# A change to a kernel

A Trainium2 kernel in Tile. Each change is traced through the code before it is run; then its result is given, and at the end why.

## The inputs

From the reference program:

~~~python
D_MODEL = 2048
BATCH = 1
SEQ = 512
DEPTH = 1
N_META = 16
CONV_W = D_MODEL // 2
N_CONV_GROUPS = 16
CONV_K = 3
RWKV_W = D_MODEL // 2
HEAD_N = 64
N_RWKV_HEADS = RWKV_W // HEAD_N
DECAY_LORA = 96
AAA_LORA = 96
GATE_LORA = 256
D_FF = 5632
FFN_K = 3
RMS_EPS = 1e-6
GN_EPS = 64e-5
DECAY_SCALE = math.exp(-0.5)
CONV_COLS = 3 * CONV_W
RWKV_COLS = 3 * RWKV_W + DECAY_LORA + AAA_LORA + GATE_LORA
IN_COLS = CONV_COLS + RWKV_COLS
kernel_name = "hymba_conv_rwkv7_hybrid_layer"
_drawn_inputs = setup_inputs
def setup_inputs(seed: int = 0) -> dict:
    key = jax.random.key(seed)
    ks = jax.random.split(key, 24)
    f32 = jnp.float32
    nrm = lambda k, shape, s: jax.random.normal(k, shape, f32) * s
    d = D_MODEL
    return {
        "x": nrm(ks[0], (BATCH, SEQ, d), 1.0),
        "meta_tokens": nrm(ks[1], (N_META, d), 1.0),
        "g_pre_mix": 1.0 + nrm(ks[2], (d,), 0.05),
        "w_in": nrm(ks[3], (d, IN_COLS), d ** -0.5),
        "conv_w": nrm(ks[4], (CONV_K, CONV_W), CONV_K ** -0.5),
        "mu_rwkv": jax.random.uniform(ks[5], (RWKV_COLS,), f32, 0.1, 0.9),
        "w_decay_up": nrm(ks[6], (DECAY_LORA, RWKV_W), 0.1 * DECAY_LORA ** -0.5),
        "w0": nrm(ks[7], (RWKV_W,), 0.5) - 0.5,
        "a_up": nrm(ks[8], (AAA_LORA, RWKV_W), 0.1 * AAA_LORA ** -0.5),
        "a0": nrm(ks[9], (RWKV_W,), 0.1),
        "g_up": nrm(ks[10], (GATE_LORA, RWKV_W), GATE_LORA ** -0.5),
        "k_k": 0.85 + nrm(ks[11], (RWKV_W,), 0.05),
        "k_a": 1.0 + nrm(ks[12], (RWKV_W,), 0.05),
        "r_k": nrm(ks[13], (N_RWKV_HEADS, HEAD_N), 0.1),
        "ln_x_w": 1.0 + nrm(ks[14], (RWKV_W,), 0.05),
        "ln_x_b": nrm(ks[15], (RWKV_W,), 0.02),
        "w_out": nrm(ks[16], (CONV_W + RWKV_W, d), (CONV_W + RWKV_W) ** -0.5),
        "g_post_mix": 1.0 + nrm(ks[17], (d,), 0.05),
        "g_pre_ffn": 1.0 + nrm(ks[18], (d,), 0.05),
        "w_gate_up": nrm(ks[19], (d, 2 * D_FF), d ** -0.5),
        "conv_ffn": nrm(ks[20], (FFN_K, D_FF), FFN_K ** -0.5),
        "w_down": nrm(ks[21], (D_FF, d), D_FF ** -0.5),
        "g_post_ffn": 1.0 + nrm(ks[22], (d,), 0.05),
    }
def setup_inputs(seed=0):
    import zlib
    import numpy as np
    out = dict(_drawn_inputs(seed))
    spreads = {}
    factors = {'w_decay_up': 8.0,
     'a_up': 3.415,
     'a0': 2.672,
     'k_k': 8.0,
     'ln_x_w': 3.116,
     'ln_x_b': 7.673}
    for name, (base, spread) in spreads.items():
        noise = np.random.default_rng([zlib.crc32(name.encode()), seed]).standard_normal(out[name].shape)
        drawn = base * np.exp(spread * noise) if base else spread * noise
        out[name] = __import__('jax').numpy.asarray(drawn.astype(out[name].dtype))
    for name, factor in factors.items():
        out[name] = (out[name] * factor).astype(out[name].dtype)
    return out
~~~

## The kernel

This version passes the check below.

~~~python
import math
import concourse.bass as bass
import concourse.tile as tile
from concourse import mybir
F32 = mybir.dt.float32
F32R = mybir.dt.float32r
AF = mybir.ActivationFunctionType
ALU = mybir.AluOpType
AX = mybir.AxisListType
PSUM = bass.MemoryType.PSUM
DRAM = bass.MemoryType.DRAM
D = 2048
SEQ = 512
META = 16
L = SEQ + META
KT = D // 128
CW = 1024
NP = 8
C = 32
NC = 17
LP = NC * C
T0 = META - 2
TY = L - T0
FF = 5632
NF = FF // 128
GF = 4
NG = NF // GF
EPS = 1e-6
GN_EPS = 64e-5
DS = math.exp(-0.5)
COLS = {}
NCOL = 0
for _n, _w in (("g_pre", KT), ("mu", 28), ("w0", NP), ("a0", NP), ("k_k", NP), ("k_a", NP), ("r_k", NP),
               ("lnw", NP), ("lnb", NP), ("conv_w", 3 * NP), ("g_post", KT), ("g_ffn", KT),
               ("conv_ffn", 3 * NF), ("g_post_ffn", KT)):
    COLS[_n] = NCOL
    NCOL += _w
T_WD, T_AD, T_GD, T_K, T_R, T_V, T_CC, T_CH, T_CB = 0, 1, 2, 4, 12, 20, 28, 36, 44
NT_IN = 52
KORD = (0, 1, 2, 3, 4, 5, 6, 8, 9, 10, 11, 12, 13, 14, 15, 7)
HP = 2000
D1, D2, D3 = 1.8, 1.92, 2.05
LAG, LATE, RELAX = 7, 6, 0
FP = ((0, 4, 8), (0, 2, 4, 8, 10))
RQ = 2
FP_ = 3
UV = 1
NS = 3.42
F3 = 0.8
PZ, MP = 512, 0
RB, WB = 3, 3
XB, N1, N2, N4, N5 = 12, 10, 5, 5, 20
PD1, PD2, PD3 = 4.19, 14.27, 1.82
ND, SD, ID, FC, LD, PO = 8.0, 19.28, 33.8, 0.68, 4.5, 7.0
def hymba(tc, I, out, ysp=None):
    nc = tc.nc
    V, S, G, PE, SP = nc.vector, nc.scalar, nc.gpsimd, nc.tensor, nc.sync
    from contextlib import ExitStack
    ctx = ExitStack()
    cp = ctx.enter_context(tc.tile_pool(name="cp", bufs=1))
    ap = ctx.enter_context(tc.tile_pool(name="ap", bufs=1))
    wp = ctx.enter_context(tc.tile_pool(name="wp", bufs=2))
    mp = ctx.enter_context(tc.tile_pool(name="mp", bufs=2, space=PSUM))
    dp = ctx.enter_context(tc.tile_pool(name="dp", bufs=1, space=DRAM))
    par = cp.tile([128, NCOL], F32, name="par")
    SP.dma_start(par, I["par"])
    cst = cp.tile([128, 256 + 64 + 32 + LP], F32, name="cst")
    z0 = cp.tile([128, 1], F32, name="z0")
    V.memset(z0, 0.0)
    S.activation(out=z0, in_=z0, func=AF.Copy, scale=1.0)
    ones = cst[:, 0:128]
    blk = cst[:, 128:256]
    gmask = cst[:, 256:320]
    amask = cst[:, 320:352]
    smask = cst[:, 352:352 + LP]
    omu = cp.tile([128, 28 + NP], F32, name="omu")
    V.tensor_scalar(out=omu[:, :28], in0=par[:, COLS["mu"]:COLS["mu"] + 28], scalar1=-1.0, scalar2=1.0,
                    op0=ALU.mult, op1=ALU.add)
    V.tensor_scalar(out=omu[:, 28:], in0=par[:, COLS["k_a"]:COLS["k_a"] + NP], scalar1=-1.0, scalar2=1.0,
                    op0=ALU.mult, op1=ALU.add)
    def pc(n, i):
        return par[:, COLS[n] + i:COLS[n] + i + 1]
    if ysp is None:
        ysp = dp.tile([KT, 128, TY], F32, name="ysp")
    def wload(src, into=None):
        raw = wp.tile([128, 512], F32, name="raw", bufs=RB)
        SP.dma_start(raw, src)
        hi, lo = into or (wp.tile([128, 512], F32R, name="whi", bufs=WB), wp.tile([128, 512], F32R, name="wlo", bufs=WB))
        S.copy(hi, raw)
        V.tensor_tensor(out=lo, in0=raw, in1=hi.bitcast(F32), op=ALU.subtract)
        return hi, lo
    def gemm(src, mov, spans, first=None, into=None, kept=None, parts=1):
        for ku in range(KT // 4):
            if kept is not None:
                hi, lo = kept[ku]
            else:
                hi, lo = wload(src[ku], into and into[ku]) if ku or first is None else first
            for k4 in range(4):
                k = ku * 4 + k4
                ws = slice(k4 * 128, k4 * 128 + 128)
                xh, xl = mov[k]
                for pi, (w, x) in enumerate(((hi, xh), (hi, xl), (lo, xh))):
                    for o, a, b in spans:
                        PE.matmul(o, w[:, ws], x[:, a:b], start=(k == 0 and pi == 0),
                                  stop=(k == KT - 1 and pi == 2))
                    if pi == 2 or parts == 3:
                        yield
    def run(g):
        for _ in g:
            pass
    def split(x, hi, lo, scale=None):
        if scale is None:
            S.copy(hi, x)
            V.tensor_tensor(out=lo, in0=x, in1=hi.bitcast(F32), op=ALU.subtract)
        else:
            S.activation(out=hi, in_=x, func=AF.Copy, scale=scale)
            V.scalar_tensor_tensor(out=lo, in0=x, scalar=scale, in1=hi.bitcast(F32), op0=ALU.mult, op1=ALU.subtract)
    def a_tiles(k, n):
        hi = ap.tile([128, L], F32R, name=f"ahi{k}")
        lo = ap.tile([128, L], F32R, name=f"alo{k}")
        return hi[:, :n], lo[:, :n]
    def rsqrt_guess(m, r, q):
        S.activation(out=r, in_=m, func=AF.Abs_reciprocal_sqrt)
        S.activation(out=q, in_=r, func=AF.Square)
        V.tensor_tensor(out=q, in0=m, in1=q, op=ALU.mult)
    def rms(ss, r, m, q, psp, tag, pb=2):
        n = r.shape[-1]
        ps = psp.tile([128, 512], F32, name="psn", tag=tag, bufs=pb)[:, :n]
        for i, x in enumerate(ss):
            PE.matmul(ps, ones, x, start=(i == 0), stop=(i == len(ss) - 1))
        V.tensor_scalar(out=m, in0=ps, scalar1=1.0 / D, scalar2=EPS, op0=ALU.mult, op1=ALU.add)
        rsqrt_guess(m, r, q)
        V.tensor_scalar(out=q, in0=q, scalar1=-0.5, scalar2=1.5, op0=ALU.mult, op1=ALU.add)
        V.tensor_tensor(out=r, in0=r, in1=q, op=ALU.mult)
    HL = ((0, 264), (264, 528))
    HY = ((0, 258), (258, TY))
    with tc.tile_pool(name="p1", bufs=1) as p1, tc.tile_pool(name="aux", bufs=2, space=PSUM) as aux, \
            tc.tile_pool(name="st", bufs=2, space=PSUM) as stp, tc.manual_schedule(engines={mybir.EngineType.PE}):
        SUV = []
        for i in range(3):
            t = p1.tile([128, 2, 2, 64], F32, name=f"SUV{i}")
            G.memset(t, 0.0)
            SUV.append(t)
        AT = p1.tile([128, 2, NC, C], F32, name="AT")
        xs = []
        ss = []
        for k in range(KT):
            xr = p1.tile([128, LP], F32, name="krv"[k % 3], bufs=2)[:, :L]
            SP.dma_start(xr, I["xT"][k])
            if k == 2:
                SP.dma_start(cst, I["cst"])
            if k == 0:
                first = wload(I["w_in"][0][0])
            hi, lo = a_tiles(k, L)
            split(xr, hi, lo, pc("g_pre", k))
            xs.append((hi, lo))
            sq = p1.tile([128, LP], F32, name=("sg", "al", "t1", "t2", "t3", "Pi")[k if k < 2 else 2 + k % 4])[:, :L]
            S.activation(out=sq, in_=xr, func=AF.Square)
            if k < 2:
                ss.append(sq)
            else:
                (G, V)[k % 2].tensor_tensor(out=ss[k % 2], in0=ss[k % 2], in1=sq, op=ALU.add)
        norm1 = []
        def inproj(t, halves, into=None):
            ps = mp.tile([128, 2, 512], F32, name="mps")
            yield from gemm(I["w_in"][t], xs, [(ps[:, i, :b - a], a, b) for i, (a, b) in enumerate(halves)],
                            first if t == 0 else None, into, None, 1 if t in (T_WD, T_AD) else FP_)
            return ps
        def evac(ps, t0, o, halves):
            rstd = norm1[0]
            if halves[0][1] - halves[0][0] == halves[1][1] - halves[1][0]:
                n = halves[0][1] - halves[0][0]
                a = halves[0][0]
                V.tensor_tensor(out=o[:, a - t0:a - t0 + 2 * n].rearrange("p (a b) -> p a b", a=2),
                                in0=ps[:, :, :n], in1=rstd[:, a:a + 2 * n].rearrange("p (a b) -> p a b", a=2),
                                op=ALU.mult)
            else:
                for i, (a, b) in enumerate(halves):
                    V.tensor_tensor(out=o[:, a - t0:b - t0], in0=ps[:, i, :b - a], in1=rstd[:, a:b], op=ALU.mult)
        def shift(ps, mi, o):
            z = p1.tile([128, L], F32, name="z", bufs=2)
            evac(ps, 0, z, HL)
            zm = p1.tile([128, L + 1], F32, name="zm")
            G.memset(zm[:, 0:1], 0.0)
            S.activation(out=zm[:, 1:], in_=z, func=AF.Copy, scale=pc("mu", mi))
            V.scalar_tensor_tensor(out=o, in0=z, scalar=omu[:, mi:mi + 1], in1=zm[:, :L], op0=ALU.mult, op1=ALU.add)
        def shifted(t, o):
            shift((yield from inproj(t, HL)), t, o)
        blkr = p1.tile([128, 128], F32R, name="blkr")
        V.tensor_copy(blkr, blk)
        def parts(x, hi, lo):
            split(x[:, :L], hi[:, :L], lo[:, :L])
            return hi, lo
        def blocksum(x):
            for a, b in HL:
                yield a, b, auxmm([(blkr, x[0]), (blkr, x[1])], a, b)
        def rtile(name):
            return p1.tile([128, LP], F32R, name=name)
        def auxmm(terms, a, b):
            ps = aux.tile([128, 512], F32, name="aux")
            for i, (w, x) in enumerate(terms):
                PE.matmul(ps[:, :b - a], w, x[:, a:b], start=(i == 0), stop=(i == len(terms) - 1))
            return ps[:, :b - a]
        xr_shape = [128, 2, 2, NC, 64]
        lox = []
        def lora_in(t):
            if t == T_WD:
                wad = p1.tile(xr_shape, F32R, name="XR", bufs=2).rearrange("p a b c d -> p (a b c d)")
                wd, ad = inproj(t, HL), inproj(T_AD, HL, [
                    (wad[:, 1024 * i:1024 * i + 512], wad[:, 1024 * i + 512:1024 * i + 1024]) for i in range(KT // 4)])
                for _ in range(KT):
                    next(wd)
                    yield
                    if _ >= LAG:
                        next(ad)
                        yield
                for _ in range(max(0, LAG - LATE)):
                    next(ad)
                    yield
                ps0 = yield from wd
                rstd = p1.tile([128, L], F32, name="rstd")
                m, q = p1.tile([128, LP], F32, name="t1"), p1.tile([128, LP], F32, name="t2")
                for a, b in HL:
                    rms([x[:, a:b] for x in ss], rstd[:, a:b], m[:, a:b], q[:, a:b], aux, "aux")
                norm1.append(rstd)
                both = p1.tile(xr_shape, F32R, name="XR", bufs=2).rearrange("p a b c d -> p (a b c d)")
                lox.extend([both[:, i * L:i * L + L] for i in (2 * n, 2 * n + 1)] for n in range(4))
                tb = p1.tile([128, 2 * C * C + C], F32, name="tb")
                o = tb[:, :L]
                shift(ps0, t, o)
                S.activation(out=o, in_=o, func=AF.Tanh)
                split(o, *lox[0])
                o = tb[:, L:2 * L]
                shift((yield from ad), T_AD, o)
                split(o, *lox[1])
            else:
                o = p1.tile([128, 2 * C * C + C], F32, name="tb")[:, :L]
                yield from shifted(t, o)
                S.activation(out=o, in_=o, func=AF.Sigmoid)
                split(o, *lox[2 + t - T_GD])
        lsp = [[dp.tile([128, L], F32, name=f"l{n}{P}") for n in range(4)] for P in range(NP)]
        def lora(P, n):
            m = 128 if n < 2 else 256
            i = (P + n) % 2
            w = p1.tile([128, 2, 9 - i, 64], F32R, name=f"BK{i}").rearrange("p a b c -> p (a b c)")
            raw, hi, lo = p1.tile([128, 256], F32, name="lr")[:, :m], w[:, :m], w[:, 512:512 + m]
            SP.dma_start(raw, I["lora"][P, :, 128 * n:128 * n + m])
            split(raw, hi, lo)
            terms = []
            for k in range(m // 128):
                x, ws = lox[n + k], slice(128 * k, 128 * k + 128)
                terms += [(hi[:, ws], x[0]), (hi[:, ws], x[1]), (lo[:, ws], x[0])]
            o = p1.tile([128, L], F32, name="lo")
            for a, b in HL:
                ps = auxmm(terms, a, b)
                if n < 2:
                    S.activation(out=o[:, a:b], in_=ps, func=AF.Sigmoid, bias=pc(("w0", "a0")[n], P))
                else:
                    S.copy(o[:, a:b], ps)
            SP.dma_start(lsp[P][n], o)
            yield (0.66 if n < 2 else 1.32), LD
        def chunked(x):
            return x.rearrange("p (c s) -> p c s", s=C)
        st = {}
        def rkv(P):
            for nm, T in (("k", T_K), ("r", T_R), ("v", T_V)):
                o = p1.tile([128, LP], F32, name=nm, bufs=2)
                G.memset(o[:, L:], 0.0)
                yield from shifted(T + P, o[:, :L])
                st[nm, P] = o
        def prep(P):
            s, p = P // 2, P % 2
            if p == 0:
                st["s", s] = (p1.tile([128, 2, 2, NC, 64], F32, name="XR", bufs=2),
                              p1.tile([128, 2, NC], F32, name="PC", bufs=2))
            XR, PC = st["s", s]
            k, r, v = st.pop(("k", P)), st.pop(("r", P)), st.pop(("v", P))
            sg = p1.tile([128, LP], F32, name="sg")
            G.memset(sg[:, L:], 0.0)
            SP.dma_start(sg[:, :L], lsp[P][0])
            al = p1.tile([128, LP], F32, name="al")
            G.memset(al[:, L:], 0.0)
            SP.dma_start(al[:, :L], lsp[P][1])
            cs = sg
            V.tensor_tensor_scan(out=cs, data0=smask, data1=sg, initial=0.0, op0=ALU.mult, op1=ALU.add)
            Pp = p1.tile([128, NC, C + 1], F32, name="PP")
            G.memset(Pp[:, :, 0:1], 1.0)
            S.activation(out=Pp[:, :, 1:], in_=chunked(cs), func=AF.Exp, scale=-DS)
            G.tensor_scalar(out=PC[:, p], in0=Pp[:, :, C], scalar1=1.0, scalar2=None, op0=ALU.mult)
            Pi = p1.tile([128, LP], F32, name="Pi")
            S.activation(out=Pi, in_=cs, func=AF.Exp, scale=DS)
            kk = p1.tile([128, LP], F32, name="kk")
            S.activation(out=kk, in_=k, func=AF.Copy, scale=pc("k_k", P))
            t1 = p1.tile([128, LP], F32, name="t1")
            S.activation(out=t1, in_=kk, func=AF.Square)
            bk = p1.tile([128, NC, 64], F32, name="bk")
            G.tensor_scalar(out=bk[:, :, C:], in0=chunked(al), scalar1=pc("k_a", P), scalar2=omu[:, 28 + P:29 + P],
                            op0=ALU.mult, op1=ALU.add)
            G.tensor_tensor(out=chunked(k), in0=chunked(k), in1=bk[:, :, C:], op=ALU.mult)
            x = parts(t1, rtile("t3"), rtile("t2"))
            yield 0, PD1
            t2 = p1.tile([128, LP], F32, name="t2")
            for a, b, ps in blocksum(x):
                V.tensor_scalar(out=t2[:, a:b], in0=ps, scalar1=1e-24, scalar2=None, op0=ALU.max)
            t3 = p1.tile([128, LP], F32, name="t3")
            rsqrt_guess(t2[:, :L], t3[:, :L], t1[:, :L])
            V.scalar_tensor_tensor(out=t3[:, :L], in0=kk[:, :L], scalar=-0.5, in1=t3[:, :L], op0=ALU.mult,
                                   op1=ALU.mult)
            V.scalar_tensor_tensor(out=kk[:, :L], in0=t1[:, :L], scalar=-3.0, in1=t3[:, :L], op0=ALU.add,
                                   op1=ALU.mult)
            G.tensor_tensor(out=al, in0=kk, in1=al, op=ALU.mult)
            for h in range(2):
                q = slice(64 * h, 64 * h + 64)
                V.scalar_tensor_tensor(out=XR[q, h, p, :, :C], in0=chunked(kk[q]), scalar=-1.0,
                                       in1=Pp[q, :, :C], op0=ALU.mult, op1=ALU.mult)
            for h in range(2):
                q = slice(64 * h, 64 * h + 64)
                G.tensor_tensor(out=XR[q, h, p, :, C:], in0=chunked(r[q]), in1=Pp[q, :, 1:], op=ALU.mult)
            V.tensor_tensor(out=bk[:, :, :C], in0=chunked(k), in1=chunked(Pi), op=ALU.mult)
            V.tensor_tensor(out=bk[:, :, C:], in0=chunked(al), in1=chunked(Pi), op=ALU.mult)
            br = p1.tile([128, LP], F32, name="t3")
            V.scalar_tensor_tensor(out=br[:, :L], in0=r[:, :L], scalar=pc("r_k", P), in1=k[:, :L], op0=ALU.mult, op1=ALU.mult)
            x = parts(br, rtile("t1"), rtile("t2"))
            yield 0.45, PD2
            for c0 in range(0, NC, 8):
                n = min(8, NC - c0)
                ps = aux.tile([128, 8, 64], F32, name="aux")
                for c in range(c0, c0 + n):
                    for h in range(2):
                        q = slice(64 * h, 64 * h + 64)
                        o = slice(64 - 64 * h, 128 - 64 * h)
                        PE.matmul(ps[o, c - c0], bk[q, c], XR[q, h, p, c], start=True, stop=True)
                for h in range(2):
                    o = slice(96 - 64 * h, 128 - 64 * h)
                    V.tensor_tensor(out=AT[32 - 32 * h:64 - 32 * h, p, c0:c0 + n], in0=ps[o, :n, :C],
                                    in1=amask[o].unsqueeze(1).to_broadcast([32, n, C]), op=ALU.mult)
                    o = slice(64 - 64 * h, 128 - 64 * h)
                    V.tensor_tensor(out=XR[o, h, p, c0:c0 + n], in0=ps[o, :n],
                                    in1=gmask[o].unsqueeze(1).to_broadcast([64, n, 64]), op=ALU.mult)
                yield 0.05 * n * 2, PD3
            for h in range(2):
                q = slice(64 * h, 64 * h + 64)
                G.tensor_tensor(out=XR[q, h, p, 1:], in0=XR[q, h, p, 1:],
                                in1=PC[q, p, :NC - 1].unsqueeze(2).to_broadcast([64, NC - 1, 64]), op=ALU.mult)
            b_ = br[:, :L]
            for a, b, ps in blocksum(x):
                V.tensor_tensor(out=b_[:, a:b], in0=ps, in1=v[:, a:b], op=ALU.mult)
            SP.dma_start(lsp[P][3], b_)
            bt = p1.tile([128, NC, 2, C], F32, name="bt", bufs=2)
            V.transpose(bt.rearrange("p c j s -> p (c j s)"), bk.rearrange("p c j -> p (c j)"))
            vt = p1.tile([128, LP], F32, name="vt", bufs=2)
            V.transpose(vt, v)
            st["m", P] = bt, vt
            yield 0.45, 0
        CH = ((0, 9), (9, NC))
        def moves(s, i):
            c0, c1 = CH[i]
            BK = p1.tile([128, 2, 9 - i, 64], F32, name=f"BK{i}")
            VT = p1.tile([128, 9 - i, 64], F32, name=f"VT{i}")
            for p in range(2):
                bt, vt = st["m", 2 * s + p]
                for q in range(4):
                    h, f = q // 2, (q % 2) * 32
                    r = slice(32 * q, 32 * q + 32)
                    for j in range(2):
                        o = 64 - 64 * h + 32 * j
                        S.copy(BK[o:o + 32, p, :c1 - c0, f:f + 32], bt[r, c0:c1, j])
                    o = 64 - 64 * h + 32 * p
                    S.copy(VT[o:o + 32, :c1 - c0, f:f + 32], chunked(vt[r])[:, c0:c1])
            d2 = st["d2", s]
            for h in range(2):
                for p in range(2):
                    q = (2 * h + p) * NC
                    SP.dma_start(AT[96 - 32 * h:128 - 32 * h, p, c0:c1], d2[q + c0:q + c1].rearrange("q s t -> s q t"))
            return BK, VT
        def ahead(s):
            st["f", s] = moves(s, 0)
            yield 0, SD
        def inverse(s):
            d1 = dp.tile([4 * NC, C, C], F32, name="d1", bufs=2)
            d2 = dp.tile([4 * NC, C, C], F32, name="d2", bufs=2)
            NQ = 4 * NC
            for h in range(2):
                SP.dma_start(d1[h * 2 * NC:(h + 1) * 2 * NC].rearrange("q s t -> s q t"),
                 AT[32 - 32 * h:64 - 32 * h].rearrange("s p c t -> s (p c) t"))
            H = C // 2
            tb = p1.tile([128, 2 * C * C + C], F32, name="tb")[:NQ]
            bb, tt = tb[:, :C * C + C], tb[:, C * C:]
            SP.dma_start(bb[:, :C * C], d1.rearrange("q s t -> q (s t)"))
            tm = p1.tile([128, 512], F32, name="tm")[:NQ]
            G.memset(tt[:, :C * C], 0.0)
            G.memset(tt[:, 0:C * C:C + 1], 1.0)
            def blocks(x):
                return x.rearrange("q (b e) -> q b e", b=2)[:, :, :H * C].rearrange("q b (s t) -> q b s t", s=H)[:, :, :, :H]
            def prod(o, a, b):
                nk, nj = b.shape[1], b.shape[2]
                ni = PZ // (nk * nj)
                for i in range(0, a.shape[1], ni):
                    m = tm[:, :PZ].rearrange("q (i j k) -> q i j k", i=ni, j=nj)
                    V.tensor_tensor(out=m, in0=b.rearrange("q k j -> q j k").unsqueeze(1).to_broadcast([NQ, ni, nj, nk]),
                                    in1=a[:, i:i + ni].unsqueeze(2).to_broadcast([NQ, ni, nj, nk]), op=ALU.mult)
                    V.tensor_reduce(out=o[:, i:i + ni], in_=m, axis=AX.X, op=ALU.add)
            bd, td = blocks(bb), blocks(tt)
            for j in range(H - 2, -1, -1):
                n = H - 1 - j
                m = tm[:, :2 * n * n].rearrange("q (b c j) -> q b c j", b=2, c=n)
                V.tensor_tensor(out=m, in0=td[:, :, j + 1:, j + 1:].rearrange("q b j c -> q b c j"),
                                in1=bd[:, :, j, j + 1:].unsqueeze(2).to_broadcast([NQ, 2, n, n]), op=ALU.mult)
                V.tensor_reduce(out=td[:, :, j, j + 1:], in_=m, axis=AX.X, op=ALU.add)
            bf = bb[:, :C * C].rearrange("q (s t) -> q s t", s=C)
            tf = tt[:, :C * C].rearrange("q (s t) -> q s t", s=C)
            Q = H // 2
            z = bf[:, H:, :H]
            prod(z[:, :, :Q], bf[:, :H, H:H + Q], tf[:, H:H + Q, H:H + Q])
            prod(z[:, :, Q:], bf[:, :H, H:], tf[:, H:, H + Q:])
            prod(tf[:, Q:H, H:], tf[:, Q:H, Q:H], z[:, Q:])
            prod(tf[:, :Q, H:], tf[:, :Q, :H], z)
            SP.dma_start(d2.rearrange("q s t -> q (s t)"), tt[:, :C * C])
            st["d2", s] = d2
            yield 0, ID
        def scan(s):
            XR, PC = st.pop(("s", s))
            BK, VT = zip(st.pop(("f", s)), moves(s, 1))
            yield 0, 0.5
            f = F3 if s == NP // 2 - 1 else 1
            yt = [p1.tile([128, L], F32, name="yt", bufs=4) for p in range(2)]
            for c in range(NC):
                cur, nxt = SUV[c % 3], SUV[(c + 1) % 3]
                for h in range(2):
                    o = 64 - 64 * h
                    for p in range(2):
                        G.tensor_scalar(out=cur[o:o + 32, h, p], in0=VT[c // 9][o + 32 * p:o + 32 * p + 32, c % 9], scalar1=1.0,
                                        scalar2=None, op0=ALU.mult)
                    if c == 0:
                        G.memset(cur[64 * h:64 * h + 64, h], 0.0)
                x0p = stp.tile([128, 2, 64], F32, name="st")
                for p in range(2):
                    for h in range(2):
                        PE.matmul(x0p[96 - 32 * h:128 - 32 * h, p], XR[:, h, p, c, :C], cur[:, h, p], start=True,
                                  stop=True)
                x0 = p1.tile([128, 2, 64], F32, name="x0", bufs=2)
                V.tensor_copy(x0[64:], x0p[64:])
                yield 0.2, D1 * f
                up = stp.tile([128, 2, 64], F32, name="st")
                for p in range(2):
                    for h in range(2):
                        i = slice(96 - 32 * h, 128 - 32 * h)
                        PE.matmul(up[96 - 64 * h:128 - 64 * h, p], AT[i, p, c], x0[i, p], start=True, stop=True)
                (V.tensor_copy if UV else S.copy)(cur[96:128, 0], up[96:128])
                V.tensor_copy(cur[32:64, 1], up[32:64])
                yield 0.2, D2 * f
                if c < NC - 1:
                    sp = stp.tile([128, 2, 64], F32, name="st")
                    for h in range(2):
                        q = slice(64 * h, 64 * h + 64)
                        o = slice(64 - 64 * h, 128 - 64 * h)
                        if c:
                            if not h:
                                s0 = p1.tile([128, 2, 64], F32, name="s0", bufs=2)
                            G.tensor_tensor(out=s0[q], in0=cur[q, h],
                                            in1=PC[q, :, c - 1].unsqueeze(2).to_broadcast([64, 2, 64]), op=ALU.mult)
                        for p in range(2):
                            PE.matmul(sp[q, p], BK[c // 9][o, p, c % 9], cur[o, h, p], start=True, stop=True)
                    for h in range(2):
                        q = slice(64 * h, 64 * h + 64)
                        if c:
                            V.tensor_tensor(out=nxt[q, h], in0=sp[q], in1=s0[q], op=ALU.add)
                        else:
                            V.tensor_copy(nxt[q, h], sp[q])
                yp = stp.tile([128, 2, C], F32, name="st")
                for p in range(2):
                    for h in range(2):
                        q = slice(64 * h, 64 * h + 64)
                        PE.matmul(yp[q, p], cur[:, h, p], XR[:, h, p, c, C:], start=True, stop=True)
                n = min(C, L - c * C)
                for p in range(2):
                    S.copy(yt[p][:, c * C:c * C + n], yp[:, p, :n])
                if c == CH[0][1] - 1:
                    st["half", s] = True
                yield 0.75, D3 * f
            for p in range(2):
                st["y", 2 * s + p] = yt[p]
        def norm(s):
            for p in range(2):
                yield from head_norm(2 * s + p, ("sg", "t1", "t2", "t3"))
        def head_norm(P, tags):
            def room(i, dtype=F32):
                return p1.tile([128, L if tags[i] == "lo" else LP], dtype, name=tags[i])
            ahead = P >= NP - 2
            if ahead:
                if P % 2:
                    t = p1.tile(xr_shape, F32, name="XR", bufs=2).rearrange("p a b c d -> p (a b c d)")
                else:
                    t = p1.tile([128, 2 * C * C + C], F32, name="tb")
                bv, g = t[:, :L], t[:, L:2 * L]
                SP.dma_start(bv, lsp[P][3])
                SP.dma_start(g, lsp[P][2])
            y = st.pop(("y", P))
            yc = room(0)[:, :L]
            x = parts(y, room(1, F32R), room(2, F32R))
            yield 0, NS
            for a, b, ps in blocksum(x):
                V.scalar_tensor_tensor(out=yc[:, a:b], in0=ps, scalar=-1.0 / 64, in1=y[:, a:b], op0=ALU.mult,
                                       op1=ALU.add)
            t1 = room(1)
            S.activation(out=t1[:, :L], in_=yc, func=AF.Square)
            x = parts(t1, room(3, F32R), room(2, F32R))
            yield 0.45, ND
            t2 = room(2)
            for a, b, ps in blocksum(x):
                V.tensor_scalar(out=t2[:, a:b], in0=ps, scalar1=1.0 / 64, scalar2=GN_EPS, op0=ALU.mult, op1=ALU.add)
            yield 0.45, ND
            t3 = room(3)
            rsqrt_guess(t2[:, :L], t3[:, :L], t1[:, :L])
            V.scalar_tensor_tensor(out=t3[:, :L], in0=yc, scalar=-0.5, in1=t3[:, :L], op0=ALU.mult, op1=ALU.mult)
            V.scalar_tensor_tensor(out=yc, in0=t1[:, :L], scalar=-3.0, in1=t3[:, :L], op0=ALU.add, op1=ALU.mult)
            if not ahead:
                bv = p1.tile([128, L], F32, name="lo")
                SP.dma_start(bv, lsp[P][3])
            V.scalar_tensor_tensor(out=yc, in0=yc, scalar=pc("lnw", P), in1=bv, op0=ALU.mult, op1=ALU.add)
            if not ahead:
                g = p1.tile([128, L], F32, name="lo")
                SP.dma_start(g, lsp[P][2])
                V.scalar_tensor_tensor(out=yc, in0=yc, scalar=pc("lnb", P), in1=g, op0=ALU.add, op1=ALU.mult)
                SP.dma_start(ysp[NP + P], yc[:, T0:])
            else:
                o = p1.tile([128, LP], F32, name="k", bufs=2)[:, T0:L]
                V.scalar_tensor_tensor(out=o, in0=yc[:, T0:], scalar=pc("lnb", P), in1=g[:, T0:], op0=ALU.add,
                                       op1=ALU.mult)
                ylast[NP + P] = o
        ylast = {}
        HC = ((T0 - 2, T0 - 2 + 258), (T0 + 256, L))
        def conv(j):
            zc = p1.tile([128, TY + 2], F32, name="zm")
            evac((yield from inproj(T_CC + j, HC)), T0 - 2, zc, HC)
            zh = p1.tile([128, TY + 2], F32, name="z", bufs=2)
            evac((yield from inproj(T_CH + j, HC)), T0 - 2, zh, HC)
            G.tensor_tensor(out=zc, in0=zc, in1=zh, op=ALU.mult)
            HB = ((T0, T0 + 258), (T0 + 258, L))
            ps = yield from inproj(T_CB + j, HB)
            u = p1.tile([128, TY], F32, name="lo")
            S.activation(out=u, in_=zc[:, 0:TY], func=AF.Copy, scale=pc("conv_w", j))
            for i in (1, 2):
                V.scalar_tensor_tensor(out=u, in0=zc[:, i:i + TY], scalar=pc("conv_w", i * NP + j), in1=u,
                                       op0=ALU.mult, op1=ALU.add)
            zb = p1.tile([128, TY], F32, name="z", bufs=2)
            evac(ps, T0, zb, HB)
            G.tensor_tensor(out=u, in0=u, in1=zb, op=ALU.mult)
            if j < NP - 1:
                SP.dma_start(ysp[j], u)
            else:
                ylast[j] = u
        done = {}
        lora_at = 0.0
        tasks = []
        def task(name, gen, after, rank):
            tasks.append([rank, name, gen, after, 0.0])
        loras = [("lora", i, n) for i in range(NP) for n in range(3)]
        for P in range(NP):
            s, p = P // 2, P % 2
            for n in range(3):
                task(("lora", P, n), lora(P, n), ([("lorain", 0)] if n < 2 else [("lorain", 2), ("lorain", 3)]), 3 + P / 10 + 2 * (n == 2))
            task(("prep", P), prep(P), [("rkv", P), ("lora", P, 0), ("lora", P, 1)] + ([("prep", P - 1)] if P else [])
                 + (([("begun", "inv", s - 1)] + loras * (P == 2) if RELAX else [("inv", s - 1)] + loras * (P == 2)) if s else []) + ([("scan", s - 2)] if s > 1 else [])
                 + ([("begun", "scan", s - 1)] if s and p else []), 1)
            if p:
                task(("inv", s), inverse(s), [("prep", P)], 0)
                task(("ahead", s), ahead(s), [("inv", s)] + (loras if s == 0 else [("half", s - 1)]), 0)
                task(("scan", s), scan(s), [("ahead", s)] + ([("scan", s - 1)] + ([("norm", s - 2)] if s > 1 else []) if s else []), 0)
                if s < NP // 2 - 1:
                    task(("norm", s), norm(s), [("scan", s)], 2)
                else:
                    task(("last", 0), head_norm(P - 1, ("sg", "t1", "t2", "t3")), [("scan", s)], 2)
                    task(("last", 1), head_norm(P, ("al", "kk", "Pi", "lo")), [("scan", s)], 2)
        rq = [(("rkv", P), rkv(P), [("prep", P - 2)] if P > 1 else []) for P in range(NP)]
        lq = [(("lorain", t), lora_in(t), []) for t in (0, 2, 3)]
        rq = lq[:1] + rq[:RQ] + lq[1:] + rq[RQ:]
        cq = [(("conv", j), conv(j), []) for j in range(NP)]
        fills = [rq, cq]
        now = 0.0
        cur = None
        held = None
        while tasks or any(fills) or cur:
            ready = [t for t in tasks if all(a in done for a in t[3])]
            for t in ready:
                t[4] = max([t[4]] + [done[a] for a in t[3]] + [lora_at] * (t[1][0] == "lora"))
            go = [t for t in ready if t[4] <= now and (t[1][0] not in ("prep", "norm") or held in (None, t[1]))]
            if go:
                t = min(go, key=lambda t: t[0])
                new = ("begun",) + t[1] not in done
                done[("begun",) + t[1]] = now
                if t[1][0] in ("prep", "norm"):
                    held = t[1]
                try:
                    with tc.high_priority(offset=MP if new and t[1][0] in ("ahead", "scan") else HP):
                        cost, delay = next(t[2])
                    if t[1][0] == "scan" and ("half", t[1][1]) in st:
                        done["half", t[1][1]] = now
                    now += cost
                    t[4] = now + delay
                    if t[1][0] == "lora":
                        lora_at = t[4]
                except StopIteration:
                    tasks.remove(t)
                    done[t[1]] = now
                    if held == t[1]:
                        held = None
                continue
            if cur is None:
                for q in fills:
                    if q and all(a in done for a in q[0][2]):
                        cur = q.pop(0)
                        break
            if cur is None:
                now = max(now + 0.1, min(t[4] for t in ready))
                continue
            try:
                next(cur[1])
                now += FC if cur[0][0] == "lorain" and cur[0][1] == 0 else FC / FP_
            except StopIteration:
                done[cur[0]] = now + PO
                cur = None
        ys = []
        for i, k in enumerate(KORD):
            if k in ylast:
                yr = ylast[k]
            else:
                yr = p1.tile([128, LP], F32, name="rv"[i % 2], bufs=2)[:, :TY]
                SP.dma_start(yr, ysp[k])
            hi, lo = a_tiles(i, TY)
            split(yr, hi, lo)
            ys.append((hi, lo))
    with tc.tile_pool(name="p2", bufs=2) as p2, tc.tile_pool(name="ps2", bufs=1, space=PSUM) as ps2:
        h = p2.tile([128, KT, TY], F32, name="h", bufs=1)
        def squares(ss, x, m):
            n = x.shape[-1]
            sq = ss if m == 0 else p2.tile([128, TY], F32, name="sq")[:, :n]
            S.activation(out=sq, in_=x, func=AF.Square)
            if 0 < m < KT - 1:
                G.tensor_tensor(out=ss, in0=ss, in1=sq, op=ALU.add)
            return sq
        def halves(name):
            return [p2.tile([128, b - a], F32, name=f"{name}{i}", bufs=1) for i, (a, b) in enumerate(HY)]
        def rms2(ss, r, tag="d"):
            n = r.shape[-1]
            m, q = (p2.tile([128, TY], F32, name="ta")[:, :n] for _ in range(2))
            rms(ss, r, m, q, ps2, tag)
        ss, r1, ss2, r2 = halves("ss"), halves("ra"), halves("sb"), halves("rb")
        hs = [a_tiles(m, TY) for m in range(KT)]
        sq = [None, None]
        def mixed(ps, m, i):
            a, b = HY[i]
            sq[i] = squares(ss[i], ps[i][:, :b - a], m)
            S.activation(out=h[:, m, a:b], in_=ps[i][:, :b - a], func=AF.Copy, scale=pc("g_post", m))
        def residual(i):
            a, b = HY[i]
            for m in range(KT):
                xr = p2.tile([128, 264], F32, name="xr", bufs=XB)[:, :b - a]
                SP.dma_start(xr, I["xT"][m, :, T0 + a:T0 + b])
                hm = p2.tile([128, 264], F32, name="xr", bufs=XB)[:, :b - a]
                V.tensor_tensor(out=hm, in0=h[:, m, a:b], in1=r1[i], op=ALU.mult)
                G.tensor_tensor(out=h[:, m, a:b], in0=hm, in1=xr, op=ALU.add)
                split(h[:, m, a:b], hs[m][0][:, a:b], hs[m][1][:, a:b], pc("g_ffn", m))
                yield
        def half(ps, i):
            a, b = HY[i]
            return [(ps[i][:, :b - a], a, b)]
        def ups():
            t = mp.tile([128, 2, 512], F32, name="mps")
            return [t[:, i] for i in range(2)], ps2.tile([128, 512], F32, name="u", bufs=2)
        def kept_weights():
            return [(p2.tile([128, SEQ], F32R, name="hhi", bufs=8), p2.tile([128, SEQ], F32R, name="hlo", bufs=8))
                    for _ in range(KT // 4)]
        def products(f, ps, pu):
            yield from gemm(I["w_gate"][f], hs, [half(ps, i)[0] for i in range(2)])
            yield from gemm(I["w_up"][f], hs, [(pu, 2, TY)])
        for m in range(KT - 3):
            t = mp.tile([128, 2, 512], F32, name="mps")
            ps = [t[:, i] for i in range(2)]
            run(gemm(I["w_out"][m], ys, [half(ps, i)[0] for i in range(2)]))
            for i in range(2):
                mixed(ps, m, i)
        acc = p2.tile([128, KT, SEQ], F32R, name="acc", bufs=1)
        with tc.manual_schedule(engines={mybir.EngineType.PE}):
            last = []
            for m in range(KT - 3, KT):
                if m == KT - 3:
                    keep = kept_weights()
                    ps = [ps2.tile([128, 512], F32, name="u", bufs=2) for _ in range(2)]
                else:
                    keep = [tuple(acc[:, ((m - KT + 2) * 4 + ku) * 2 + j] for j in range(2)) for ku in range(KT // 4)]
                    t = mp.tile([128, 2, 512], F32, name="mps")
                    ps = [t[:, i] for i in range(2)]
                run(gemm(I["w_out"][m], ys, half(ps, 0), into=keep))
                mixed(ps, m, 0)
                last.append((ps, keep))
            n = 0
            res = iter(())
            for m, (ps, keep) in zip(range(KT - 3, KT), last):
                for _ in gemm(None, ys, half(ps, 1), kept=keep):
                    n += 1
                    if n == N1:
                        rms2([ss[0], sq[0]], r1[0])
                        res = residual(0)
                    if n % 2 == 0:
                        next(res, None)
                mixed(ps, m, 1)
            run(res)
            f0 = ups()
            keep = [kept_weights() for _ in range(2)]
            res = iter(())
            for i, ((a, b), (c, d)) in enumerate(zip(HY, ((2, 258), (258, TY)))):
                gg = gemm(I["w_gate"][0], hs, half(f0[0], i), **{("into", "kept")[i]: keep[0]})
                gu = gemm(I["w_up"][0], hs, [(f0[1][:, c - 2:d - 2], c, d)], **{("into", "kept")[i]: keep[1]})
                for n, _ in enumerate(zip(gg, gu)):
                    if i == 0 and n == N2:
                        rms2([ss[1], sq[1]], r1[1])
                        res = residual(1)
                    next(res, None)
                run(gu)
                run(res)
            f1 = ups()
            for n, _ in enumerate(products(1, *f1)):
                for i, (a, b) in enumerate(HY):
                    if n < KT:
                        sq[i] = squares(ss2[i], h[:, n, a:b], n)
                    if n == N5:
                        rms2([ss2[i], sq[i]], r2[i])
        hid = {}
        def gateup(f):
            ps, pu = f0 if f == 0 else f1 if f == 1 else ups()
            if f > 1:
                run(products(f, ps, pu))
            zg = p2.tile([128, TY], F32, name="ta")
            for i, (a, b) in enumerate(HY):
                V.tensor_tensor(out=zg[:, a:b], in0=ps[i][:, :b - a], in1=r2[i], op=ALU.mult)
            u = p2.tile([128, SEQ], F32, name="sq")
            S.activation(out=u, in_=zg[:, 0:SEQ], func=AF.Copy, scale=pc("conv_ffn", f))
            for i in (1, 2):
                V.scalar_tensor_tensor(out=u, in0=zg[:, i:i + SEQ], scalar=pc("conv_ffn", i * NF + f), in1=u,
                                       op0=ALU.mult, op1=ALU.add)
            S.activation(out=u, in_=u, func=AF.Silu)
            for i, (a, b) in enumerate(((2, 258), (258, TY))):
                G.tensor_tensor(out=u[:, a - 2:b - 2], in0=u[:, a - 2:b - 2], in1=r2[i][:, 2 - 2 * i:], op=ALU.mult)
            V.tensor_tensor(out=u, in0=u, in1=pu, op=ALU.mult)
            hi = p2.tile([128, SEQ], F32R, name="hhi", bufs=8)
            lo = p2.tile([128, SEQ], F32R, name="hlo", bufs=8)
            split(u, hi, lo)
            hid[f] = (hi, lo)
        acc = p2.tile([128, KT, SEQ], F32, name="acc", bufs=1)
        def down(g, a, b, after, keep=None, kept=None):
            for m in range(KT):
                hi, lo = kept[m] if kept else wload(I["w_down"][g, m], keep and keep[m])
                pd = ps2.tile([128, 512], F32, name="u" if b - a < SEQ and m % 2 else "d", bufs=2)[:, :b - a]
                for i in range(GF):
                    xh, xl = hid[g * GF + i]
                    ws = slice(i * 128, i * 128 + 128)
                    for pi, (w, x) in enumerate(((hi, xh), (hi, xl), (lo, xh))):
                        PE.matmul(pd, w[:, ws], x[:, a:b], start=(i == 0 and pi == 0), stop=(i == GF - 1 and pi == 2))
                if g == 0:
                    S.copy(acc[:, m, a:b], pd)
                else:
                    V.tensor_tensor(out=acc[:, m, a:b], in0=acc[:, m, a:b], in1=pd, op=ALU.add)
                after(m)
        for g in range(NG):
            for i in range(GF):
                gateup(g * GF + i)
            if g:
                down(g - 1, 0, SEQ, lambda m: None)
        HS = SEQ // 2
        keep = [a_tiles(m, SEQ) for m in range(KT)]
        ss3, r3 = halves("ss"), halves("ra")
        def square(i):
            a, b = i * HS, i * HS + HS
            def f(m):
                if i == 0 and m == 2:
                    V.tensor_scalar(out=z0, in0=acc[:, 0, 0:1], scalar1=0.0, scalar2=1.0, op0=ALU.mult, op1=ALU.add)
                    S.activation(out=z0, in_=z0, func=AF.Abs_reciprocal_sqrt)
                sq[i] = squares(ss3[i][:, :HS], acc[:, m, a:b], m)
                S.activation(out=acc[:, m, a:b], in_=acc[:, m, a:b], func=AF.Copy, scale=pc("g_post_ffn", m))
            return f
        def finish(i, m, n):
            a, b = i * HS, i * HS + HS
            o = acc[:, m:m + n, a:b]
            V.tensor_tensor(out=o, in0=o, in1=r3[i][:, :HS].unsqueeze(1).to_broadcast([128, n, HS]), op=ALU.mult)
            e = G if m in FP[i] else V
            e.tensor_tensor(out=o, in0=o, in1=h[:, m:m + n, 2 + a:2 + b], op=ALU.add)
        def store(i, m, n):
            a, b = i * HS, i * HS + HS
            SP.dma_start(out[m:m + n, :, a:b].rearrange("m p t -> p m t"), acc[:, m:m + n, a:b])
        with tc.manual_schedule(engines={mybir.EngineType.PE}):
            down(NG - 1, 0, HS, square(0), keep=keep)
        with tc.manual_schedule(engines={mybir.EngineType.PE, mybir.EngineType.DVE}):
            second = square(1)
            def after(m):
                second(m)
                if m == N4:
                    rms2([ss3[0][:, :HS], sq[0]], r3[0][:, :HS], "u")
                if N4 < m <= N4 + 8:
                    finish(0, 2 * (m - N4 - 1), 2)
                    if (m - N4) % 2 == 0:
                        store(0, 2 * (m - N4 - 2), 4)
            down(NG - 1, HS, SEQ, after, kept=keep)
            rms2([ss3[1][:, :HS], sq[1]], r3[1][:, :HS], "u")
            for m in range(0, KT, 2):
                finish(1, m, 2)
                store(1, m, 2)
    ctx.close()
def layout(np, inp):
    A = {k: np.asarray(v) for k, v in inp.items()}
    r = {}
    x = np.concatenate([A["meta_tokens"], A["x"][0]], axis=0)
    r["xT"] = x.T.reshape(KT, 128, L)
    def tiles(w):
        k, n = w.shape
        return w.reshape(k // 512, 4, 128, n // 128, 128).transpose(3, 0, 2, 1, 4).reshape(n // 128, k // 512, 128, 512)
    w = A["w_in"]
    o = 3 * CW
    def pad(a, n):
        return np.concatenate([a, np.zeros(a.shape[:-1] + (n - a.shape[-1],), a.dtype)], axis=-1)
    o3 = o + 3 * CW
    cols = [pad(w[:, o3:o3 + 96], 128), pad(w[:, o3 + 96:o3 + 192], 128), w[:, o3 + 192:o3 + 448],
            w[:, o + CW:o + 2 * CW], w[:, o:o + CW], w[:, o + 2 * CW:o + 3 * CW],
            w[:, CW:2 * CW], w[:, 2 * CW:3 * CW], w[:, :CW]]
    r["w_in"] = tiles(np.concatenate(cols, axis=1))
    r["w_out"] = tiles(A["w_out"].reshape(KT, 128, D)[list(KORD)].reshape(D, D))
    r["w_gate"] = tiles(A["w_gate_up"][:, :FF])
    r["w_up"] = tiles(A["w_gate_up"][:, FF:])
    r["w_down"] = A["w_down"].reshape(NG, GF, 128, KT, 128).transpose(0, 3, 2, 1, 4).reshape(NG, KT, 128, 512)
    def up(w):
        w = w.reshape(-1, NP, 128).transpose(1, 0, 2)
        return np.concatenate([w, np.zeros((NP, 128 - w.shape[1], 128), w.dtype)], axis=1)
    gup = A["g_up"].reshape(2, 128, NP, 128).transpose(2, 1, 0, 3).reshape(NP, 128, 256)
    r["lora"] = np.concatenate([up(A["w_decay_up"]), up(A["a_up"]), gup], axis=2)
    def col(v):
        return v.reshape(-1, 128).T
    mu = A["mu_rwkv"]
    mo = 3 * CW
    mus = [pad(mu[mo:mo + 96], 128), pad(mu[mo + 96:mo + 192], 128), mu[mo + 192:],
           mu[CW:2 * CW], mu[:CW], mu[2 * CW:3 * CW]]
    r["par"] = np.concatenate([col(v) for v in (
        A["g_pre_mix"], np.concatenate(mus), A["w0"], A["a0"], A["k_k"], A["k_a"], A["r_k"].reshape(-1), A["ln_x_w"],
        A["ln_x_b"], A["conv_w"].reshape(-1), A["g_post_mix"], A["g_pre_ffn"], A["conv_ffn"].reshape(-1),
        A["g_post_ffn"])], axis=1)
    f = np.float32
    pi = np.arange(128)[:, None]
    s = pi % 32
    t = np.arange(32)[None, :]
    isk = (pi // 32) % 2 == 0
    gm = np.concatenate([((s < t) & isk), s <= t], axis=1)
    am = s < t
    blk = (pi // 64) == (np.arange(128)[None, :] // 64)
    sm = np.broadcast_to((np.arange(LP) % C != 0)[None, :], (128, LP))
    r["cst"] = np.concatenate([np.ones((128, 128)), blk, gm, am, sm], axis=1).astype(f)
    return {k: np.ascontiguousarray(v) for k, v in r.items()}
def kernel(**inputs):
    import numpy as np
    import concourse.bacc as bacc
    from concourse.bass_utils import run_bass_kernel_spmd
    arrays = layout(np, inputs)
    nc = bacc.Bacc("TRN2", target_bir_lowering=False, num_devices=1, dynamic_dma_scratch_size=1024)
    I = {k: nc.dram_tensor(k + "_dram", v.shape, mybir.dt.from_np(v.dtype), kind="ExternalInput").ap()
         for k, v in arrays.items()}
    out = nc.dram_tensor("out_dram", (KT, 128, SEQ), F32, kind="ExternalOutput").ap()
    with tile.TileContext(nc, schedule_with_timeline_sim=True) as tc:
        hymba(tc, I, out)
    r = run_bass_kernel_spmd(nc, [{k + "_dram": v for k, v in arrays.items()}], core_ids=[0])
    got = np.asarray(r.results[0]["out_dram"])
    return np.ascontiguousarray(got.reshape(D, SEQ).T)[None]
~~~

## The check

Each version is built for the chip and then run in the instruction-level simulator with its race detector on. The run must end, and the outputs must be finite and agree with the reference within bounds. A version can fail by a data race, a semaphore race, a deadlock, NaN or inf, wrong values, a read of memory that it has not written, or a refusal by the build. The simulator fills memory that was never written with NaN and refuses most reads of bytes that still belong to an earlier tile. Tile gives a tile its slot at its first write; tiles of one tag take their slots in the order in which the code first writes them, while other ready work may be reordered; a deadlock over slots is found when the kernel is built.

## Change 1, to the kernel above

~~~diff
--- before.py
+++ after.py
@@ -28,6 +28,8 @@
 EPS = 1e-6
 GN_EPS = 64e-5
 DS = math.exp(-0.5)
+def mark(n):
+    pass
 COLS = {}
 NCOL = 0
 for _n, _w in (("g_pre", KT), ("mu", 28), ("w0", NP), ("a0", NP), ("k_k", NP), ("k_a", NP), ("r_k", NP),
@@ -45,7 +47,7 @@
 RQ = 2
 FP_ = 3
 UV = 1
-NS = 3.42
+NS, NSE, NDE = 3.42, 5.0, 10.0
 F3 = 0.8
 PZ, MP = 512, 0
 RB, WB = 3, 3
@@ -63,7 +65,7 @@
     mp = ctx.enter_context(tc.tile_pool(name="mp", bufs=2, space=PSUM))
     dp = ctx.enter_context(tc.tile_pool(name="dp", bufs=1, space=DRAM))
     par = cp.tile([128, NCOL], F32, name="par")
-    SP.dma_start(par, I["par"])
+    SP.dma_start(par[:, :KT], I["par"][:, :KT])
     cst = cp.tile([128, 256 + 64 + 32 + LP], F32, name="cst")
     z0 = cp.tile([128, 1], F32, name="z0")
     V.memset(z0, 0.0)
@@ -147,6 +149,8 @@
         for k in range(KT):
             xr = p1.tile([128, LP], F32, name="krv"[k % 3], bufs=2)[:, :L]
             SP.dma_start(xr, I["xT"][k])
+            if k == 1:
+                SP.dma_start(par[:, KT:], I["par"][:, KT:])
             if k == 2:
                 SP.dma_start(cst, I["cst"])
             if k == 0:
@@ -498,7 +502,7 @@
             y = st.pop(("y", P))
             yc = room(0)[:, :L]
             x = parts(y, room(1, F32R), room(2, F32R))
-            yield 0, NS
+            yield 0, NS if ahead else NSE
             for a, b, ps in blocksum(x):
                 V.scalar_tensor_tensor(out=yc[:, a:b], in0=ps, scalar=-1.0 / 64, in1=y[:, a:b], op0=ALU.mult,
                                        op1=ALU.add)
@@ -509,7 +513,7 @@
             t2 = room(2)
             for a, b, ps in blocksum(x):
                 V.tensor_scalar(out=t2[:, a:b], in0=ps, scalar1=1.0 / 64, scalar2=GN_EPS, op0=ALU.mult, op1=ALU.add)
-            yield 0.45, ND
+            yield 0.45, ND if ahead else NDE
             t3 = room(3)
             rsqrt_guess(t2[:, :L], t3[:, :L], t1[:, :L])
             V.scalar_tensor_tensor(out=t3[:, :L], in0=yc, scalar=-0.5, in1=t3[:, :L], op0=ALU.mult, op1=ALU.mult)
@@ -587,6 +591,7 @@
             go = [t for t in ready if t[4] <= now and (t[1][0] not in ("prep", "norm") or held in (None, t[1]))]
             if go:
                 t = min(go, key=lambda t: t[0])
+                mark("%s%d" % t[1][:2])
                 new = ("begun",) + t[1] not in done
                 done[("begun",) + t[1]] = now
                 if t[1][0] in ("prep", "norm"):
@@ -614,12 +619,14 @@
             if cur is None:
                 now = max(now + 0.1, min(t[4] for t in ready))
                 continue
+            mark("%s%s" % (cur[0] + ("",))[:2])
             try:
                 next(cur[1])
                 now += FC if cur[0][0] == "lorain" and cur[0][1] == 0 else FC / FP_
             except StopIteration:
                 done[cur[0]] = now + PO
                 cur = None
+        mark("out")
         ys = []
         for i, k in enumerate(KORD):
             if k in ylast:
@@ -706,6 +713,7 @@
                         next(res, None)
                 mixed(ps, m, 1)
             run(res)
+            mark('ffn')
             f0 = ups()
             keep = [kept_weights() for _ in range(2)]
             res = iter(())
@@ -767,6 +775,7 @@
                 gateup(g * GF + i)
             if g:
                 down(g - 1, 0, SEQ, lambda m: None)
+        mark('fin')
         HS = SEQ // 2
         keep = [a_tiles(m, SEQ) for m in range(KT)]
         ss3, r3 = halves("ss"), halves("ra")
~~~

### Trace

1. The diff, hunk by hunk.
- Module level: `def mark(n): pass`. It touches no buffer.
- `NS, NSE, NDE = 3.42, 5.0, 10.0`. These are planner delays.
- The load of `par` (pool `cp`, bufs=1, [128, NCOL] F32) becomes `SP.dma_start(par[:, :KT], I["par"][:, :KT])`, which covers columns 0 to 15.
- In the `for k in range(KT)` loop, at `k == 1`: `SP.dma_start(par[:, KT:], I["par"][:, KT:])`, which covers columns 16 to the end.
- `head_norm`: the first yield delay becomes `NS if ahead else NSE`, and the third becomes `ND if ahead else NDE`. This moves the place of PE work and of tags "sg", "t1", "t2", "t3", "lo".
- Five `mark(...)` calls: two in the planner loop, then "out", 'ffn' and 'fin'.

2. Do the `mark` calls raise in Python? `"%s%d" % t[1][:2]`: the slice binds before `%`. `t[1]` is a tuple such as `("lora", 0, 2)`, cut to `("lora", 0)`, or `("prep", 3)`, `("last", 1)`. Every second entry is an int, so `%d` accepts it. `"%s%s" % (cur[0] + ("",))[:2]` with `cur[0] = ("rkv", 4)` gives `("rkv", 4, "")`, then two entries for two `%s`. No local in `hymba` is called `mark`, so the module function is found. The body is `pass`, so nothing is emitted.

3. The column map of `par`, in numbers. `g_pre` is 0..15, `mu` 16..43, `w0` 44..51, `a0` 52..59, `k_k` 60..67, `k_a` 68..75, `r_k` 76..83, `lnw` 84..91, `lnb` 92..99, `conv_w` 100..123, `g_post` 124..139, `g_ffn` 140..155, `conv_ffn` 156..287, `g_post_ffn` 288..303. NCOL = 304. The two DMAs write [0,16) and [16,304), disjoint and together complete. Both sides of each have shapes [128,16] and [128,288], so the shapes are legal.

4. Does the early loop get what it needs from the first piece? `split(xr, hi, lo, pc("g_pre", k))` reads column k, for k = 0, 7 and 15: all below 16. These are traced after the first DMA, and Tile adds the wait on its semaphore. The reads at k = 0, before the second DMA is traced, use column 0 only.

5. Who else reads `par` before the loop reaches k == 1? The lines between the two DMAs are unchanged:
`V.tensor_scalar(out=omu[:, :28], in0=par[:, COLS["mu"]:COLS["mu"] + 28], ...)` reads columns 16..43.
`V.tensor_scalar(out=omu[:, 28:], in0=par[:, COLS["k_a"]:COLS["k_a"] + NP], ...)` reads columns 68..75.
Both stand directly after the `omu` tile call, at the top of `hymba`, before the pools of phase 1 open. Under the old code the whole of `par` had been loaded above them. Now only [0,16) has been.

6. Can Tile place those two reads after the second DMA? Dependencies come from the order in which the accesses are traced. The read of 16..43 is traced first and the write of 16..303 later, so the edge between them is write-after-read: the DMA waits for the Vector instructions, not the other way round. There is no read-after-write edge to wait on, since no earlier instruction writes those bytes. Reordering of ready work does not cross that edge. So on every schedule the two instructions read bytes that no one has written.

7. Could those bytes hold something valid anyway? `par` is the first tile of pool `cp` with bufs=1, opened first and closed only by `ctx.close()`. No earlier tile lived there, so the bytes are the simulator's NaN fill. The slot itself is assigned, because the DMA into columns 0..15 is the tile's first write; a missing slot therefore does not stop the build.

8. Where would the values go? `omu = -1 * NaN + 1 = NaN` in all 36 columns. `shift` uses `scalar=omu[:, mi:mi + 1]` for the lora inputs and every k, r, v tile, and `prep` uses `omu[:, 28 + P:29 + P]` for k. The NaN would reach `XR`, `SUV`, the `yt` tiles and the output. `omu` is never written a second time. The NaN is a consequence of the unwritten read, which comes first.

9. The other readers of columns 16 and up include `pc("mu", mi)` in `shift`, `pc("w0", P)` in `lora`, `pc("k_k", P)` in `prep`, `pc("conv_w", j)` and `pc("g_post", m)`. All are traced after the k loop, so the second DMA stands before them with a read-after-write wait. Only the two `omu` instructions are exposed.

10. Do the longer delays in `head_norm` break tag sharing? They apply for P < 6 only. `norm` and `prep` share "sg", "t1", "t2" and "t3", and `held in (None, t[1])` keeps one from starting while the other is open, whatever the delay. `bv` and `g` in tag "lo" are taken after the third yield and used with no yield between. In `conv`, `u` in "lo" is also taken after the last `yield from`. A longer delay lets more fill work and `lora` tasks in between, but none of these leaves an open "lo" tile across a yield. The exception is `ylast[7] = u`, which stays live until the final splits, and `("last", 1)` also takes "lo". Its order against conv 7 depends on the planner's clock, which cannot be replayed fully here. A wait there would need only the final split of `u`, which is not a PE instruction; that leaves a small residual risk.

11. PE order under `manual_schedule` still follows the planner's generated order, and the `psn` and `aux` tiles are taken and consumed in the same code stretch, so the moved steps leave no accumulation group half open in those banks.

12. Weighing. The read of `par[:, 16:44]` and `par[:, 68:76]` ahead of any write is certain on every schedule and is met within the first instructions of the run. The NaN in `omu` follows from it, and could be how a checker words the same fault. The residual "lo" question is only possible. The forecast is a failure as a read of memory that was never written, with NaN as the second candidate.

Verdict before the run: it reads memory that it has not written, or goes out of bounds (chance of passing: 3 in 100).

### Result

The version read memory that it had not written, or went out of bounds.

~~~text
RuntimeError: Attempt to read data for sbuf tensor par_69 (id: 6) accessed memory that's uninitialized
~~~

## Trying a fix

Step 5 found this fault: `par_69` is the `par` tile, and its unwritten bytes are columns 16..43 and 68..75, read for `omu`. The repair must trace both reads after the second load; moving them keeps the split load, unlike widening the first piece.

~~~diff
--- before.py
+++ after.py
@@ -77,8 +77,4 @@
     smask = cst[:, 352:352 + LP]
     omu = cp.tile([128, 28 + NP], F32, name="omu")
-    V.tensor_scalar(out=omu[:, :28], in0=par[:, COLS["mu"]:COLS["mu"] + 28], scalar1=-1.0, scalar2=1.0,
-                    op0=ALU.mult, op1=ALU.add)
-    V.tensor_scalar(out=omu[:, 28:], in0=par[:, COLS["k_a"]:COLS["k_a"] + NP], scalar1=-1.0, scalar2=1.0,
-                    op0=ALU.mult, op1=ALU.add)
     def pc(n, i):
         return par[:, COLS[n] + i:COLS[n] + i + 1]
@@ -152,4 +148,8 @@
             if k == 1:
                 SP.dma_start(par[:, KT:], I["par"][:, KT:])
+                V.tensor_scalar(out=omu[:, :28], in0=par[:, COLS["mu"]:COLS["mu"] + 28], scalar1=-1.0, scalar2=1.0,
+                                op0=ALU.mult, op1=ALU.add)
+                V.tensor_scalar(out=omu[:, 28:], in0=par[:, COLS["k_a"]:COLS["k_a"] + NP], scalar1=-1.0, scalar2=1.0,
+                                op0=ALU.mult, op1=ALU.add)
             if k == 2:
                 SP.dma_start(cst, I["cst"])
~~~

Both reads now follow the DMA that writes columns 16..303, so Tile makes them wait for it, and every reader of `omu` is traced after the k loop. No tile is added, and `omu` first written inside the loop is like `cst`, which already is. The remaining risk is what the first fault hid: the longer `NSE` and `NDE` delays move PE work and the order of tag "lo". That risk is small beside the certain cure. Chance of passing: 90 in 100.

The patched version passed the check.

The run confirms the cure: both reads wait for the DMA that fills their columns, with no more order than they need; it was not run on a chip. The longer `head_norm` delays and the `mark` calls passed along with it, none tested alone. "The repair must trace both reads after the second load" is too strong: a first piece of columns 0 to 75 would also cover them, and the load would still be split, so "unlike widening the first piece" is wrong as well. Given up: `omu` now waits for the later load.

## Why change 1 failed

The deciding rule is that Tile tracks dependencies in the order in which the code issues accesses: of the writes to its bytes, a read in straight code with no manual dependency waits only for those issued before it. It comes from how Tile builds its waits. Before the change, the single `SP.dma_start(par, I["par"])` stood above the two `omu` calls and gave them that wait.

A chip would be harmed too (not run): `omu` would be computed from leftover SBUF bytes and never rewritten, and `shift` and `prep` use it.

The trace in hindsight. The forecast was right, and steps 5 and 6 decided it. The column map of step 3 recounts correctly to 304. Step 10 left the "lo" order between conv 7 and `("last", 1)` open, because the planner's clock was not replayed. A deadlock over slots is found at the build, and this version failed later, at a read in the simulator; the patched version also keeps the longer delays and the same "lo" uses and was built and passed, so no slot deadlock arises there. It also leaves the `mark` calls in place, which bears out step 2. Step 10 is wrong that a longer delay lets `lora` tasks in between: `("ahead", 0)` waits for every task in `loras`, and each `norm` comes after `("scan", 0)`, so none is left by then. Its conclusion does not depend on this.

To carry over. When one load of a parameter tile is split and part of it moved later, list every reader of the moved columns, setup arithmetic included, and check that each is issued after the DMA that writes its columns.
